# Start-up warm-up and finer first-slice splits for the projections, reordered attention units, and a new division of the final row sums

A Trainium2 kernel in raw Bass, reviewed for correctness before it was run.

## The reference

~~~python
import math
import jax, jax.numpy as jnp
from jax import lax
import numpy as np
D_MODEL = 1024
BATCH = 1
SEQ = 1024
DEPTH = 1
DEC_BATCH = 8
DEC_SEQ = 4
PAST_LEN = 8192
PAGE_SIZE = 128
HEAD_DIM = 64
D_A = D_MODEL // 2
N_HEADS_A = D_A // HEAD_DIM
DILATED_PATTERNS = ((128, 1), (512, 4), (2048, 16))
MAX_WINDOW = max(w for w, _ in DILATED_PATTERNS)
BAND_BLOCK = 128
POOL_WINDOWS = (2, 4, 8, 16)
N_POOL_GROUPS = len(POOL_WINDOWS)
D_B = D_MODEL // 4
POOL_GROUP_DIM = D_B // N_POOL_GROUPS
POOL_BUF = max(POOL_WINDOWS) - 1
D_C = D_MODEL // 4
N_HEADS_C = D_C // HEAD_DIM
N_MEM = 256
D_MIX = D_A + D_B + D_C
D_IN = 3 * D_A + D_B + D_C
SPLITS = (D_A, 2 * D_A, 3 * D_A, 3 * D_A + D_B)
N_EXPERT_GROUPS = 4
EXPERTS_PER_GROUP = 8
TOP_K_INNER = 2
D_EXPERT = D_MODEL // 4
DN_ALPHA = (2.0 * DEPTH) ** 0.25
DN_BETA = (8.0 * DEPTH) ** -0.25
LN_EPS = 1e-5
ATTN_SCALE = HEAD_DIM ** -0.5
kernel_name = "hymba_dilated_pool_hmoe_step"
def alibi_slopes(n):
    return 2.0 ** (-8.0 * jnp.arange(1, n + 1, dtype=jnp.float32) / n)
def layer_norm(x, g, b):
    xf = x.astype(jnp.float32)
    mu = jnp.mean(xf, -1, keepdims=True)
    var = jnp.mean(jnp.square(xf - mu), -1, keepdims=True)
    return ((xf - mu) * lax.rsqrt(var + LN_EPS) * g.astype(jnp.float32) + b.astype(jnp.float32)).astype(x.dtype)
def _heads(t, h):
    return t.reshape(t.shape[:-1] + (h, HEAD_DIM))
def _to_strided(t, d):
    B, S = t.shape[:2]
    rest = t.shape[2:]
    t = jnp.swapaxes(t.reshape((B, S // d, d) + rest), 1, 2)
    return t.reshape((B * d, S // d) + rest)
def _from_strided(t, B, d):
    L = t.shape[1]
    rest = t.shape[2:]
    t = jnp.swapaxes(t.reshape((B, d, L) + rest), 1, 2)
    return t.reshape((B, L * d) + rest)
def _dilated_band_prompt(q, k, v, window, dilation, slopes):
    B = q.shape[0]
    n_steps = window // dilation
    blk = BAND_BLOCK
    qs, ks, vs = _to_strided(q, dilation), _to_strided(k, dilation), _to_strided(v, dilation)
    N, L, H, hd = qs.shape
    nb = -(-L // blk)
    Lp = nb * blk
    qb = jnp.pad(qs, ((0, 0), (0, Lp - L), (0, 0), (0, 0))).reshape(N, nb, blk, H, hd)
    def band(t):
        t = jnp.pad(t, ((0, 0), (blk, Lp - L), (0, 0), (0, 0))).reshape(N, nb + 1, blk, H, hd)
        return jnp.concatenate([t[:, :-1], t[:, 1:]], axis=2)
    kb, vb = band(ks), band(vs)
    s = jnp.einsum('nbqhd,nbkhd->nbhqk', qb, kb).astype(jnp.float32) * ATTN_SCALE
    steps = jnp.arange(blk)[:, None] + blk - jnp.arange(2 * blk)[None, :]
    key_pos = jnp.arange(nb)[:, None] * blk - blk + jnp.arange(2 * blk)[None, :]
    valid = ((steps >= 0) & (steps <= n_steps))[None] & (key_pos >= 0)[:, None, :]
    dist = (steps * dilation).astype(jnp.float32)
    s = s - slopes[:, None, None] * dist[None]
    s = jnp.where(valid[None, :, None], s, -jnp.inf)
    m = jnp.max(s, -1, keepdims=True)
    p = jnp.exp(s - m)
    den = jnp.sum(p, -1)
    o = jnp.einsum('nbhqk,nbkhd->nbqhd', p, vb.astype(jnp.float32)) / jnp.swapaxes(den, 2, 3)[..., None]
    lse = jnp.swapaxes(m[..., 0] + jnp.log(den), 2, 3)
    o = o.reshape(N, Lp, H, hd)[:, :L]
    lse = lse.reshape(N, Lp, H)[:, :L]
    return _from_strided(o, B, dilation), _from_strided(lse, B, dilation)
def _dilated_sample(q, kc, vc, wb, slopes):
    T = q.shape[1]
    outs, lses = [], []
    for window, dil in DILATED_PATTERNS:
        n_steps = window // dil
        i = jnp.arange(n_steps + 1)
        idx = wb + jnp.arange(T)[:, None] - i[None, :] * dil
        valid = idx >= 0
        idxc = jnp.maximum(idx, 0)
        kg, vg = kc[:, idxc], vc[:, idxc]
        s = jnp.einsum('bthd,btnhd->bhtn', q, kg).astype(jnp.float32) * ATTN_SCALE
        s = s - slopes[:, None, None] * (i * dil).astype(jnp.float32)[None, None, :]
        s = jnp.where(valid[None, None], s, -jnp.inf)
        m = jnp.max(s, -1, keepdims=True)
        p = jnp.exp(s - m)
        den = jnp.sum(p, -1)
        o = jnp.einsum('bhtn,btnhd->bthd', p, vg.astype(jnp.float32)) / jnp.swapaxes(den, 1, 2)[..., None]
        outs.append(o)
        lses.append(jnp.swapaxes(m[..., 0] + jnp.log(den), 1, 2))
    return _mix_dilations(outs, lses)
def _mix_dilations(outs, lses):
    w = jax.nn.softmax(jnp.stack(lses), axis=0)
    return jnp.sum(w[..., None] * jnp.stack(outs), axis=0)
def _multi_pool(u, pos, w_pool, pool_scale):
    N, L, _ = u.shape
    uf = u.astype(jnp.float32)
    c = jnp.cumsum(uf, axis=1)
    pooled = []
    for g, w in enumerate(POOL_WINDOWS):
        cg = c[..., g * POOL_GROUP_DIM:(g + 1) * POOL_GROUP_DIM]
        lag = jnp.pad(cg, ((0, 0), (w, 0), (0, 0)))[:, :L]
        cnt = jnp.minimum(w, pos + 1).astype(jnp.float32)
        pooled.append((cg - lag) / cnt[None, :, None])
    diff = jnp.stack(pooled, axis=2) - uf.reshape(N, L, N_POOL_GROUPS, POOL_GROUP_DIM)
    out = jnp.einsum('nlgc,gce->nlge', diff, w_pool.astype(jnp.float32)).reshape(N, L, D_B)
    return out * pool_scale.astype(jnp.float32)
def _mem_attention(q, km, vm):
    s = jnp.einsum('nlhd,nmhd->nhlm', q, km).astype(jnp.float32) * ATTN_SCALE
    p = jax.nn.softmax(s, axis=-1)
    return jnp.einsum('nhlm,nmhd->nlhd', p, vm.astype(jnp.float32))
def _merge(x, attn, pool, memo, w_o):
    lead = x.shape[:2]
    cat = jnp.concatenate([attn.reshape(lead + (D_A,)).astype(x.dtype), pool.astype(x.dtype),
                           memo.reshape(lead + (D_C,)).astype(x.dtype)], axis=-1)
    return cat @ w_o
def _mixer_prompt(x, mem, w_in, w_mem_kv, w_pool, pool_scale, w_o):
    B, S, _ = x.shape
    slopes = alibi_slopes(N_HEADS_A)
    q_a, k_a, v_a, u_b, q_c = jnp.split(x @ w_in, SPLITS, axis=-1)
    q_a, k_a, v_a = _heads(q_a, N_HEADS_A), _heads(k_a, N_HEADS_A), _heads(v_a, N_HEADS_A)
    outs, lses = [], []
    for window, dil in DILATED_PATTERNS:
        o, l = _dilated_band_prompt(q_a, k_a, v_a, window, dil, slopes)
        outs.append(o)
        lses.append(l)
    attn = _mix_dilations(outs, lses)
    pool = _multi_pool(u_b, jnp.arange(S), w_pool, pool_scale)
    km, vm = jnp.split(mem @ w_mem_kv, 2, axis=-1)
    km, vm = _heads(km, N_HEADS_C), _heads(vm, N_HEADS_C)
    memo = _mem_attention(_heads(q_c, N_HEADS_C), km, vm)
    y = _merge(x, attn, pool, memo, w_o)
    wbp = min(MAX_WINDOW, S)
    return y, k_a[:, S - wbp:], v_a[:, S - wbp:], u_b[:, S - POOL_BUF:], km, vm
def _mixer_sample(x, win_k, win_v, pool_buf, mem_k, mem_v, w_in, w_pool, pool_scale, w_o):
    T = x.shape[1]
    wb = win_k.shape[1]
    pb = pool_buf.shape[1]
    slopes = alibi_slopes(N_HEADS_A)
    q_a, k_a, v_a, u_b, q_c = jnp.split(x @ w_in, SPLITS, axis=-1)
    q_a, k_a, v_a = _heads(q_a, N_HEADS_A), _heads(k_a, N_HEADS_A), _heads(v_a, N_HEADS_A)
    kc = jnp.concatenate([win_k.astype(k_a.dtype), k_a], axis=1)
    vc = jnp.concatenate([win_v.astype(v_a.dtype), v_a], axis=1)
    attn = _dilated_sample(q_a, kc, vc, wb, slopes)
    useq = jnp.concatenate([pool_buf.astype(u_b.dtype), u_b], axis=1)
    pos = PAST_LEN - pb + jnp.arange(pb + T)
    pool = _multi_pool(useq, pos, w_pool, pool_scale)[:, pb:]
    memo = _mem_attention(_heads(q_c, N_HEADS_C), mem_k, mem_v)
    y = _merge(x, attn, pool, memo, w_o)
    return y, kc[:, T:], vc[:, T:], useq[:, T:]
def _hier_moe(x, w_r1, b_r1, w_r2, b_r2, w_gate, w_up, w_down):
    p1 = jax.nn.softmax((x @ w_r1).astype(jnp.float32) + b_r1.astype(jnp.float32), axis=-1)
    v1, g_sel = lax.top_k(p1, 1)
    l2 = jnp.einsum('nd,gde->nge', x, w_r2).astype(jnp.float32) + b_r2.astype(jnp.float32)
    l2_sel = jnp.take_along_axis(l2, g_sel[:, :, None], axis=1)[:, 0]
    v2, e_idx = lax.top_k(l2_sel, TOP_K_INNER)
    w2 = jax.nn.softmax(v2, axis=-1)
    inner = jnp.sum(w2[..., None] * jax.nn.one_hot(e_idx, EXPERTS_PER_GROUP, dtype=jnp.float32), axis=1)
    gate = v1[:, 0, None, None] * jax.nn.one_hot(g_sel[:, 0], N_EXPERT_GROUPS, dtype=jnp.float32)[:, :, None] * inner[:, None, :]
    y = jnp.zeros(x.shape, jnp.float32)
    for g in range(N_EXPERT_GROUPS):
        hg = jnp.einsum('nd,edf->nef', x, w_gate[g])
        hu = jnp.einsum('nd,edf->nef', x, w_up[g])
        a = jax.nn.silu(hg) * hu * gate[:, g, :, None].astype(x.dtype)
        y = y + jnp.einsum('nef,efd->nd', a, w_down[g]).astype(jnp.float32)
    return y.astype(x.dtype)
def _post_block(x, mix, ln1_g, ln1_b, ln2_g, ln2_b, w_r1, b_r1, w_r2, b_r2, w_gate, w_up, w_down):
    h1 = layer_norm(DN_ALPHA * x + mix, ln1_g, ln1_b)
    f = _hier_moe(h1.reshape(-1, h1.shape[-1]), w_r1, b_r1, w_r2, b_r2, w_gate, w_up, w_down).reshape(h1.shape)
    return layer_norm(DN_ALPHA * h1 + f, ln2_g, ln2_b)
def setup_inputs(seed: int = 0) -> dict:
    key = jax.random.key(seed)
    ks = jax.random.split(key, 24)
    wb = min(MAX_WINDOW, PAST_LEN)
    nrm = jax.random.normal
    f32 = jnp.float32
    return {
        "x_prompt": nrm(ks[0], (BATCH, SEQ, D_MODEL), f32),
        "x_sample": nrm(ks[1], (DEC_BATCH, DEC_SEQ, D_MODEL), f32),
        "cache_win_k": nrm(ks[2], (DEPTH, DEC_BATCH, wb, N_HEADS_A, HEAD_DIM), f32),
        "cache_win_v": nrm(ks[3], (DEPTH, DEC_BATCH, wb, N_HEADS_A, HEAD_DIM), f32),
        "state_pool": nrm(ks[4], (DEPTH, DEC_BATCH, POOL_BUF, D_B), f32),
        "cache_mem_k": nrm(ks[5], (DEPTH, DEC_BATCH, N_MEM, N_HEADS_C, HEAD_DIM), f32),
        "cache_mem_v": nrm(ks[6], (DEPTH, DEC_BATCH, N_MEM, N_HEADS_C, HEAD_DIM), f32),
        "mem_prompt": nrm(ks[7], (BATCH, N_MEM, D_MODEL), f32),
        "w_in": nrm(ks[8], (DEPTH, D_MODEL, D_IN), f32) * D_MODEL ** -0.5,
        "w_mem_kv": nrm(ks[9], (DEPTH, D_MODEL, 2 * D_C), f32) * D_MODEL ** -0.5,
        "w_pool": nrm(ks[10], (DEPTH, N_POOL_GROUPS, POOL_GROUP_DIM, POOL_GROUP_DIM), f32) * POOL_GROUP_DIM ** -0.5,
        "pool_scale": 1.0 + 0.1 * nrm(ks[11], (DEPTH, D_B), f32),
        "w_o": nrm(ks[12], (DEPTH, D_MIX, D_MODEL), f32) * (D_MIX ** -0.5 * DN_BETA),
        "ln1_g": 1.0 + 0.05 * nrm(ks[13], (DEPTH, D_MODEL), f32),
        "ln1_b": 0.02 * nrm(ks[14], (DEPTH, D_MODEL), f32),
        "ln2_g": 1.0 + 0.05 * nrm(ks[15], (DEPTH, D_MODEL), f32),
        "ln2_b": 0.02 * nrm(ks[16], (DEPTH, D_MODEL), f32),
        "w_r1": nrm(ks[17], (DEPTH, D_MODEL, N_EXPERT_GROUPS), f32) * D_MODEL ** -0.5,
        "b_r1": 0.01 * nrm(ks[18], (DEPTH, N_EXPERT_GROUPS), f32),
        "w_r2": nrm(ks[19], (DEPTH, N_EXPERT_GROUPS, D_MODEL, EXPERTS_PER_GROUP), f32) * D_MODEL ** -0.5,
        "b_r2": 0.01 * nrm(ks[20], (DEPTH, N_EXPERT_GROUPS, EXPERTS_PER_GROUP), f32),
        "w_gate": nrm(ks[21], (DEPTH, N_EXPERT_GROUPS, EXPERTS_PER_GROUP, D_MODEL, D_EXPERT), f32) * D_MODEL ** -0.5,
        "w_up": nrm(ks[22], (DEPTH, N_EXPERT_GROUPS, EXPERTS_PER_GROUP, D_MODEL, D_EXPERT), f32) * D_MODEL ** -0.5,
        "w_down": nrm(ks[23], (DEPTH, N_EXPERT_GROUPS, EXPERTS_PER_GROUP, D_EXPERT, D_MODEL), f32) * (D_EXPERT ** -0.5 * DN_BETA),
    }
def reference(x_prompt, x_sample, cache_win_k, cache_win_v, state_pool, cache_mem_k, cache_mem_v, mem_prompt,
              w_in, w_mem_kv, w_pool, pool_scale, w_o, ln1_g, ln1_b, ln2_g, ln2_b,
              w_r1, b_r1, w_r2, b_r2, w_gate, w_up, w_down):
    h_p, h_s = x_prompt, x_sample
    wk_p, wv_p, pl_p, mk_p, mv_p = [], [], [], [], []
    wk_s, wv_s, pl_s = [], [], []
    for l in range(DEPTH):
        mix_p, k_new, v_new, u_new, km, vm = _mixer_prompt(h_p, mem_prompt, w_in[l], w_mem_kv[l], w_pool[l], pool_scale[l], w_o[l])
        h_p = _post_block(h_p, mix_p, ln1_g[l], ln1_b[l], ln2_g[l], ln2_b[l], w_r1[l], b_r1[l], w_r2[l], b_r2[l], w_gate[l], w_up[l], w_down[l])
        wk_p.append(k_new); wv_p.append(v_new); pl_p.append(u_new); mk_p.append(km); mv_p.append(vm)
        mix_s, kbuf, vbuf, ubuf = _mixer_sample(h_s, cache_win_k[l], cache_win_v[l], state_pool[l], cache_mem_k[l], cache_mem_v[l], w_in[l], w_pool[l], pool_scale[l], w_o[l])
        h_s = _post_block(h_s, mix_s, ln1_g[l], ln1_b[l], ln2_g[l], ln2_b[l], w_r1[l], b_r1[l], w_r2[l], b_r2[l], w_gate[l], w_up[l], w_down[l])
        wk_s.append(kbuf); wv_s.append(vbuf); pl_s.append(ubuf)
    return (h_p, h_s, jnp.stack(wk_p), jnp.stack(wv_p), jnp.stack(pl_p), jnp.stack(mk_p), jnp.stack(mv_p),
            jnp.stack(wk_s), jnp.stack(wv_s), jnp.stack(pl_s))
_drawn_inputs = setup_inputs
def setup_inputs(seed=0):
    import zlib
    import numpy as np
    out = dict(_drawn_inputs(seed))
    spreads = {}
    factors = {'ln2_b': 2.858, 'b_r1': 7.765, 'b_r2': 13.933}
    for name, (base, spread) in spreads.items():
        noise = np.random.default_rng([zlib.crc32(name.encode()), seed]).standard_normal(out[name].shape)
        drawn = base * np.exp(spread * noise) if base else spread * noise
        out[name] = __import__('jax').numpy.asarray(drawn.astype(out[name].dtype))
    for name, factor in factors.items():
        out[name] = (out[name] * factor).astype(out[name].dtype)
    return out
~~~

## The kernel before

This version passed the check below.

Parts that the change does not touch are left out, as marked.

~~~python
from contextlib import ExitStack
import concourse.bass as bass
import numpy as np
from concourse import mybir
F32 = mybir.dt.float32
F32R = mybir.dt.float32r
U32 = mybir.dt.uint32
ALU = mybir.AluOpType
ACT = mybir.ActivationFunctionType
AX = mybir.AxisListType
P = 128
D = 1024
KT = D // P
SEQ = 1024
DB, DT = 8, 4
SMP = DB * DT
TOK = SEQ + SMP
CH = SEQ // P + 1
HD = 64
HA, HC = 8, 4
D_A, D_B, D_C = 512, 256, 256
N_MEM = 256
WB = 2048
PB = 15
PATTERNS = ((128, 1), (512, 4), (2048, 16))
NG, EPG = 4, 8
NE = NG * EPG
DE = 256
ALPHA = 2.0 ** 0.25
EPS = 1e-5
QS = -(HD ** -0.5)
MASKED = 1e30
FAR = [16 * j + t for j in range((WB - 512) // 16) for t in range(DT)]
NEAR = list(range(WB - 512, WB))
ROWS = FAR + NEAR
NK = len(ROWS)
KC = NK // 4
NVT = NK // P
ARENA = 51984
COPIES_PROJ, COPIES_RING = 22, 5
CAP = 112
NPAIR = 2 * TOK
BLOCKS = NPAIR // CAP
# ... lines 44 to 84 left out
def build(nc, I, O):
    ctx = ExitStack()
    with ctx:
        def sem(name):
            return ctx.enter_context(nc.semaphore(name))
        def overlay(name, off, a, b):
            with ExitStack() as place:
                if off:
                    place.enter_context(nc.sbuf_tensor(name + "_before", [P, off], F32))
                t = place.enter_context(nc.sbuf_tensor(name, [P, a * b], F32R))
            return t[:, :].rearrange("p (a b) -> p a b", a=a)
        XH, XL = overlay("x_high", 27024, KT, TOK), overlay("x_low", 18576, KT, TOK)
        WH = [overlay(f"w_high{sl}", 39568 + 8192 * sl, KT, 512) for sl in range(2)]
        WL = [overlay(f"w_low{sl}", 35472 + 8192 * sl, KT, 512) for sl in range(2)]
        WOH, WOL = overlay("wo_high", 0, KT, D), overlay("wo_low", 27024, KT, D)
        CATH, CATL = overlay("cat_high", 8448, 1, KT * TOK)[:, 0], overlay("cat_low", 35472, 1, KT * TOK)[:, 0]
        GU_AT, GUH_AT = (8448, 18576, 37520, 27024), (22672, 4096)
        GUH = [overlay(f"gu_high{s}", GUH_AT[s], KT, 2 * DE) for s in range(2)]
        GUL = [overlay(f"gu_low{s}", GU_AT[s], KT, 2 * DE) for s in range(4)]
        XGH = [overlay(f"xg_high{s}", (33168, 16896)[s], KT, CAP) for s in range(2)]
        XGL = [overlay(f"xg_low{s}", (34064, 14592)[s], KT, CAP) for s in range(2)]
        arenas = [(lo, hi, ctx.enter_context(nc.sbuf_tensor(name, [P, hi - lo], F32))) for name, lo, hi in
                  (("front", 0, 18576), ("middle", 18576, 27024), ("back", 27024, ARENA))]
        PS = ctx.enter_context(nc.psum_tensor("psum", [P, 8 * 512], F32))
        CS = ctx.enter_context(nc.sbuf_tensor("consts", [P, 4 * P + 34 + 2 * CH], F32))
        ST = ctx.enter_context(nc.sbuf_tensor("stats", [P, 420], F32))
        h1_d = nc.dram_tensor("h1_d", [TOK, D], F32, kind="Internal").ap()
        pair_d = nc.dram_tensor("pair_d", [NPAIR, D], F32, kind="Internal").ap()
# ... lines 113 to 128 left out
        QT, KTT, QC, UH = at(0, 4, TOK), at(4224, 4, TOK), at(8448, 2, TOK), 16
        V = at(10560, CH, D_A)
        KM, VM = at(15168, 2, N_MEM), at(15680, 2, D_C)
        UP = at(16192, 2, UH + SEQ)
        US = at(16192 + 2 * (UH + SEQ), 2, DB, PB + DT)
        USF = at(16192 + 2 * (UH + SEQ), 2 * DB, PB + DT)
        SS = at(16192, 2, 960)
        CAT = at(18576, KT, TOK)
        PA, PBUF = at(18576 + 6 * TOK, 2, UH + SEQ), at(18576 + 2 * TOK, 2, UH + SEQ)
        XF, WF = at(18576, KT, TOK), [at(35472 + 8192 * s, KT, 512) for s in range(2)]
        MT = at(39568, KT, N_MEM)
        RING = [27024, 27024 + 4096]
        SP = [at(x, 1024) for x in (35472, 36496, 37520, 38544, 41616, 42640)]
        PTB = [at(39568 + 512 * s, 4, P) for s in range(4)]
        PTS = at(18576 + 6 * TOK, 2, 8, P)
        TB = [[at(43664 + 2048 * a + 1024 * b, 1024) for b in range(2)] for a in range(2)]
        QBD = at(47760, 2, 4, 4, 32)
        QBM = at(48784, 2, DB, 32)
        PMS, PTM = at(49296, N_MEM), at(49552, 2, P)
        SBIAS = at(49808, 960)
        KN = at(51280, 512)
        OA = at(51280, 512)
        SA, SBF = at(27024 + 3584, 2, DB, PB + DT), at(31120 + 3584, 2, DB, PB + DT)
        WO = at(27024, KT, D)
        H1 = at(35472, CH, D)
        GB = at(44688, 2, D)
        XR = [at(46736 + D * s, D) for s in range(2)]
        H1T = at(50832, KT, P)
        WRT = at(16896, KT, 36)
        GUF = [at(x, KT, 2 * DE) for x in GU_AT]
        WD = [at(x, 2, D) for x in (12544, 41616, 44688, 46736, 48784)]
        XG = [at(x, D) for x in (31120, 32144, 50832, 35472, 36496)]
        SIL = [at(256 * s, DE) for s in range(2)]
        ACTV = [at(512 + 256 * s, DE) for s in range(2)]
        AT = [at(3072 + 256 * s, 2, P) for s in range(2)]
        YS = [at(1024 + D * s, D) for s in range(2)]
        OXGT, OSIL = at(20624, KT, P), at(8192, 2, P)
        GB2 = at(37520, 2, D)
        YP = [at(off, 2, D) for off in (18576, 20624, 22672, 24720, 27024, 29072, 31120, 33168, 44688)]
        RF = [at(2048 + D * c, D) for c in range(CH)]
        SPARE = at(11264, D)
        MN, DEN, RD = ST[:, 0:96], ST[:, 96:192], ST[:, 192:288]
        SMN, SDEN, SRD = ST[:, 288:291], ST[:, 291:294], ST[:, 294:297]
        BN = ST[:, 300:300 + 24].rearrange("p (c s) -> p c s", c=2)
        MV = ST[:, 330:330 + 4 * CH].rearrange("p (c s) -> p c s", c=CH)
        MV2 = ST[:, 370:370 + 4 * CH].rearrange("p (c s) -> p c s", c=CH)
        EPSC = ST[:, 297:298]
        PSC = ST[:, 298:300]
        WPL2 = ctx.enter_context(nc.sbuf_tensor("w_pool2", [P, 2, 64], F32))
        RT = ctx.enter_context(nc.sbuf_tensor("routing", [P, 72], F32))
        FLAG = at(35300, 1).bitcast(U32)
        CNT, NB = at(35301, NE), at(35333, NE)
        EB = at(35365, BLOCKS).bitcast(U32)
        OPOS, OVAL = at(15872 + 512, 2, CH), at(15872 + 530, 2, CH, 4)
        OLF, OLI = at(16500, 4), at(16504, 2).bitcast(U32)
        OPRE = [at(16510, NE), at(16542, NE)]
        OTMP = at(18576, BLOCKS, NE)
# ... lines 186 to 199 left out
        s_xp, s_xe, s_sexp, s_smin, s_srd = sem("s_xp"), sem("s_xe"), sem("s_sexp"), sem("s_smin"), sem("s_srd")
        s_dve, s_pl, s_qb, s_wol, s_wor = (sem(n) for n in ("s_dve", "s_pl", "s_qb", "s_wol", "s_wor"))
        s_wo = [sem(f"s_wo{i}") for i in range(2)]
        s_gb, s_mix, s_r, s_mv, s_t = (sem(n) for n in ("s_gb", "s_mix", "s_r", "s_mv", "s_t"))
# ... lines 204 to 220 left out
        s_zero, s_ysum, s_vsum, s_root = (sem(n) for n in ("s_zero", "s_ysum", "s_vsum", "s_root"))
        s_f1, s_mean2, s_sq2, s_std2, s_fo = (sem(n) for n in ("s_f1", "s_mean2", "s_sq2", "s_std2", "s_fo"))
        s_out = sem("s_out")
        o_pos, o_eb, o_oh, o_ohx, o_idx = (sem(n) for n in ("o_pos", "o_eb", "o_oh", "o_ohx", "o_idx"))
        o_free = sem("o_free")
        o_w, o_g, o_s = sem("o_w"), sem("o_g"), sem("o_s")
        o_tp, o_xgt, o_gu, o_sil, o_at, o_y, o_yd = (sem(n) for n in
                                                           ("o_tp", "o_xgt", "o_gu", "o_sil", "o_at", "o_y", "o_yd"))
        block = ctx.enter_context(nc.Block())
        OWN_SUM = (0, 1, 4, 8)
        PE_SUM = [c for c in range(CH) if c not in OWN_SUM]
        def row_sum(c):
            if c in OWN_SUM:
                return YP[c][:, 0, :]
            j = PE_SUM.index(c)
            return PS[:, 1024 * (j % 4):1024 * (j % 4) + 1024]
        def summed(eng, c):
            if c in PE_SUM:
                eng.wait_ge(s_ysum, PE_SUM.index(c) + 1)
            else:
                eng.wait_ge(s_vsum, OWN_SUM.index(c) + 1)
        def overflow(eng):
            eng.wait_ge(s_flag, 1)
# ... lines 244 to 246 left out
        W_G = {"q": 0, "k": 1, "v": 2, "u": 3, "m": 4}
        W_SLOT = [0, 1, 0, 1, 0]
        proj = []
        def parts(high, low, *ix):
            return tuple(t[(slice(None),) + ix] for t in (high, low))
        def proj_tile(dest3, grp, col):
            sl = W_SLOT[W_G[grp]]
            return [(d, lambda k, c=col, sl=sl: parts(WH[sl], WL[sl], k, slice(c, c + P)),
                     lambda k, a=a, n=n: parts(XH, XL, k, slice(a, a + n)), W_G[grp], s, P, n)
                    for d, a, n, s in dest3]
        W3 = TOK // 3
        for dest, grp, scale in ((QT, "q", QS), (KTT, "k", 1.0)):
            for m in range(4):
                proj += proj_tile([(dest[:, m, a:a + W3], a, W3, scale) for a in range(0, TOK, W3)], grp, m * P)
        for c in range(CH):
            proj.append((V[0:rows(c), c, :], lambda k, c=c: parts(XH, XL, k, slice(c * P, c * P + rows(c))),
                         lambda k: parts(WH[0], WL[0], k, slice(0, 512)), W_G["v"], 1.0, rows(c), 512))
        for m in range(2):
            proj += proj_tile([(QC[:, m, a:a + W3], a, W3, QS) for a in range(0, TOK, W3)], "u", D_B + m * P)
        for m in range(2):
            proj += proj_tile([(UP[:, m, UH:UH + W3], 0, W3, 1.0), (UP[:, m, UH + W3:UH + 2 * W3], W3, W3, 1.0),
                               ((UP[:, m, UH + 2 * W3:UH + SEQ], US[:, m, :, PB:PB + DT]), 2 * W3, W3, 1.0)], "u", m * P)
        n_x = len(proj)
        for m in range(2):
            proj.append((KM[:, m, :], lambda k, m=m: WF[0][:, k, m * P:m * P + P], lambda k: MT[:, k, :], W_G["m"], 1.0, P, N_MEM))
        for m in range(2):
            proj.append((VM[:, m, :], lambda k, m=m: MT[:, k, m * P:m * P + P], lambda k: WF[0][:, k, 256:512], W_G["m"], 1.0, P, N_MEM))
        NPROJ = len(proj)
        last_of = {g: max(n for n, t in enumerate(proj) if t[3] == g) for g in range(5)}
        def proj_out(n, copy):
            d, _, _, _, _, m, w = proj[n]
            src = bank(n % 8)[0:m, 0:w]
            if isinstance(d, tuple):
                copy(d[0], src[:, 0:w - SMP])
                return copy(d[1], src[:, w - SMP:w].rearrange("p (b t) -> p b t", t=DT))
            return copy(d, src)
        def proj_done(eng, n):
            eng.wait_ge(s_pe_d, n // 2 + 1)
            if n >= 1:
                eng.wait_ge(s_pe_a, (n + 1) // 2)
        splits = []
        for k in range(KT):
            splits += [(s_xk[k], 32, XF[:, k, :], XH[:, k, :], XL[:, k, :]),
                       (s_xk[k], 32, WF[0][:, k, :], WH[0][:, k, :], WL[0][:, k, :])]
        for g in (1, 2, 3):
            sl = W_SLOT[g]
            splits += [(s_w[g], 16) + tuple(t[sl][:, k:k + 2, :] for t in (WF, WH, WL)) for k in range(0, KT, 2)]
        splits_of = {0: range(0, 2 * KT), 1: range(2 * KT, 2 * KT + 4), 2: range(2 * KT + 4, 2 * KT + 8), 3: range(2 * KT + 8, 2 * KT + 12)}
        def rounded_part(act, j):
            load, count, full, high, _ = splits[j]
            act.wait_ge(load, count)
            nc.scalar.copy(high, full).then_inc(s_hi, 1)
        def rest(dve, j):
            _, _, full, high, low = splits[j]
            dve.wait_ge(s_hi, j + 1)
            nc.vector.tensor_tensor(low, full, high.bitcast(F32), ALU.subtract).then_inc(s_lo, 1)
        def splits_after(n):
            for g in (2, 3):
                q = n // 2 - (last_of[g - 2] // 2 + 1)
                if 0 <= q < 4:
                    return [splits_of[g][q]]
            return []
        def wo_parts(k):
            return WO[:, k, :], WOH[:, k, :], WOL[:, k, :]
        def cat_parts(c):
            m = rows(c)
            blocks = (t[:, D * c:D * c + KT * m].rearrange("p (k n) -> p k n", k=KT) for t in (CATH, CATL))
            return (CAT[:, :, c * P:c * P + m],) + tuple(blocks)
        WO_SPLIT_AT = {40: 0, 42: 1, 44: 2, 46: 3}
        WO_EARLY = len(WO_SPLIT_AT)
        units = [("w", hp, i) for hp in range(4) for i in range(8)] + [("c", hp, i) for hp in range(2) for i in range(8)]
        NU, W_UNITS = len(units), 32
        items = []
        unit_items = []
        for u, (kind, hp, i) in enumerate(units):
            nb = i + 1 if kind == "w" else 2
            unit_items.append(list(range(len(items), len(items) + (nb + 1) // 2)))
            items += [(u, list(range(b0, min(b0 + 2, nb))), nb) for b0 in range(0, nb, 2)]
        NI = len(items)
        on_act = [units[u][0] == "w" or n % 2 == 1 for n, (u, _, _) in enumerate(items)]
        copied = [sum(on_act[m] == on_act[n] for m in range(n + 1)) for n in range(NI)]
        def item_done(eng, n):
# ... lines 329 to 337 left out
        for j, e in enumerate(sample_steps):
            extra[32 - len(sample_steps) + j].append(e)
        extra[32].append(("ms",))
        extra[34].append(("mt",))
# ... lines 342 to 345 left out
        xbank = {e: 6 + (u + 1) % 2 for u in range(-1, NU) for e in extra[u]}
        x_before = [sum(len(extra[w]) for w in range(-1, u)) for u in range(NU)]
        ring_user = [e for e in xlist if e[0] in ("ss", "pv", "ms", "mpv")]
        ring_no = {e: n for n, e in enumerate(ring_user)}
# ... lines 350 to 356 left out
        def score_at(u, s):
            return 1024 * (u // 2 % 2) + 512 * s + 256 * (u % 2) if units[u][0] == "c" else 1024 * s
        def to_score(u):
            return [u + 2] if u < W_UNITS - 2 else [v for v in (u + 2, u + 3) if v < NU and u % 2 == 0]
        def to_exp(u):
# ... lines 362 to 395 left out
        RE = [at(17920 + CH * NE * k, CH, NE) for k in range(2)]
        RVT = [at(17184 + CH * NE * k, CH, NE) for k in range(2)]
        RVG = [at(15488 + CH * NE * k, CH, NE) for k in range(2)]
        RX = at(16064, CH, NE)
        RM, RMP = ([ST[:, NE * n:NE * n + NE] for n in r] for r in (range(0, 2), range(2, 5)))
        LX, RL, RS, DOWN = (ST[:, NE * n:NE * n + NE] for n in range(5, 9))
        ONCE = at(51856, P)
        L1 = ONCE[:, 0:CH * NG].rearrange("p (c g) -> p c g", c=CH)
        m1, p1, v1, v2, r1, r2, W2 = (ONCE[:, CH * n:CH * n + CH] for n in range(4, 11))
        TOPG = ONCE[:, 100:104]
        OH = [at(48784 + P * n, P) for n in range(16)] + [at(8192 + P * n, P) for n in range(2)]
        OOH = [at(50832 + P * s, P) for s in range(4)]
        IDX = at(34960, 3 * NE).bitcast(U32)
        IDF = at(35056, 3 * NE)
# ... lines 410 to 414 left out
        GS = IDF[:, 2 * NE:3 * NE]
# ... lines 416 to 420 left out
        def _(sp):
            xv = I["xT"].rearrange("(k p) n -> p k n", p=P)
            wv = I["w_in"]
            for k in range(KT):
                sp.dma_start(XF[:, k, :], xv[:, k, :]).then_inc(s_xk[k], 16)
                sp.dma_start(WF[0][:, k, :], wv[0][:, k, :]).then_inc(s_xk[k], 16)
                if k == 1:
                    sp.dma_start(CS[:, :], I["c_small"]).then_inc(s_const, 16)
            sp.dma_start(WF[1], wv[1]).then_inc(s_w[1], 16)
            sp.dma_start(USF[:, :, 0:PB], I["stateT"]).then_inc(s_state, 16)
            sp.dma_start(WPL2[:, :, :], I["w_pool"].rearrange("(m h) c e -> (h c) m e", h=2)).then_inc(s_state, 16)
# ... lines 432 to 444 left out
            for n, e in enumerate(ring_user):
# ... lines 446 to 458 left out
                if n == 1:
# ... lines 460 to 470 left out
                    for b in range(DB):
                        sp.dma_start(O["win_k_s"][b, WB - DT:WB, :], KN[DT * b:DT * b + DT, :]).then_inc(s_store, 16)
                    for c in range(COPIES_PROJ, COPIES_PROJ + COPIES_RING):
                        copy_cache(c)
# ... lines 475 to 490 left out
            for c in range(CH):
# ... lines 492 to 505 left out
                if c == 6:
                    sp.wait_ge(s_lo, len(splits) + CH)
                    for half in range(2):
                        load_gu(sp, 1, half)
# ... lines 510 to 560 left out
        def _(pe):
            def mm(out, lhsT, rhs, start, stop):
                return nc.tensor.matmul(out, lhsT, rhs, start=start, stop=stop, skip_group_check=True)
            def product(n, k):
                _, lt, rh, g, _, m, w = proj[n]
                out, l, r = bank(n % 8)[0:m, 0:w], lt(k), rh(k)
                if g == 4:
                    return mm(out, l, r, k == 0, k == KT - 1)
                mm(out, l[0], r[0], k == 0, False)
                mm(out, l[0], r[1], False, False)
                return mm(out, l[1], r[0], False, k == KT - 1)
            for k in range(KT):
                pe.wait_ge(s_lo, 2 * k + 2)
                for n in range(8):
                    last = product(n, k)
                    if k == KT - 1:
                        last.then_inc(s_proj, 1)
            for n in range(8, NPROJ):
                g = proj[n][3]
                if 1 <= g < 4:
                    pe.wait_ge(s_lo, splits_of[g][-1] + 1)
                if g == 4:
                    pe.wait_ge(s_w[4], 16)
                    pe.wait_ge(s_mem, 16)
# ... lines 585 to 590 left out
            def scores(u):
                kind, hp, i = units[u]
                if u and units[u - 1][0] == "w":
                    pe.wait_ge(s_min, 2 * u)
                if u >= W_UNITS + 4 and u % 2 == 0:
                    pe.wait_ge(s_exp, 2 * (u - 2))
                width = P * (i + 1) if kind == "w" else N_MEM
                for a in range(0, width, 512):
                    w = min(512, width - a)
                    for s in range(2):
                        h = slice(64 * s, 64 * s + 64)
                        q = (QT if kind == "w" else QC)[h, hp, i * P:i * P + P]
                        k = (KTT if kind == "w" else KM)[h, hp, a:a + w]
                        o = score_at(u, s) + a
                        last = mm(PS[:, o:o + w], q, k, True, True)
                        if a + w == width:
                            last.then_inc(s_S, 1)
# ... lines 608 to 724 left out
            def mix(c, n, ks):
                if n == 0 and c >= 2 and ks[0] == 0:
                    pe.wait_ge(s_r, c - 1)
                m = rows(c)
                pe.wait_ge(s_lo, len(splits) + c + 1)
                o = PS[0:m, 1024 * (c % 2) + 512 * n:1024 * (c % 2) + 512 * n + 512]
                for k in ks:
# ... lines 732 to 743 left out
            def h1_transposes(c):
                pe.wait_ge(s_h1, c + 1)
                m = rows(c)
                for hf in range(2):
                    if c >= 1:
                        pe.wait_ge(s_hte, 2 * (c - 1) + hf + 1)
                    for j in range(4):
                        k = 4 * hf + j
                        last = nc.tensor.transpose(bank(4 + hf)[:, j * P:j * P + m], H1[0:m, c, k * P:k * P + P], ident[0:m, 0:m])
                    last.then_inc(s_ht, 1)
            def router(c):
# ... lines 755 to 763 left out
            def rank(c):
# ... lines 765 to 768 left out
                o = ranks(c)
                mm(o, tri[0:m, 0:m], RM[c % 2][0:m, :], True, False)
                mm(o, ones[:, 0:m], RMP[c % 3], False, True).then_inc(s_rank, 1)
            def positions(c):
                m = rows(c)
                pe.wait_ge(s_oh, 2 * c + 1)
                mm(bank(2)[:, 0:NE], OH[2 * c][0:m, :], RVT[0][0:m, c, :], c == 0, c == CH - 1)
                pe.wait_ge(s_oh, 2 * c + 2)
                mm(bank(2)[:, 0:2 * NE].rearrange("p (a e) -> p a e", a=2), OH[2 * c + 1][0:m, :],
                   RVT[1][0:m, c, :].unsqueeze(1).broadcast_to([m, 2, NE]), False, c == CH - 1).then_inc(s_ohx, 1)
            def gates(c):
                m = rows(c)
                for k in range(2):
                    last = mm(bank(7)[:, 320:320 + NE], OH[2 * c + k][0:m, :], RVG[k][0:m, c, :],
                              c == 0 and k == 0, c == CH - 1 and k == 1)
                return last
            def busy(out, n):
                for _ in range(n):
                    mm(out, ident, CS[:, 0:4 * P], True, True)
            first, second = range(0, 2), range(2, KT)
            for c in range(CH):
                mix(c, 0, first)
                if c >= 2:
                    rank(c - 2)
                mix(c, 0, second)
                if c:
                    h1_transposes(c - 1)
                mix(c, 1, first)
                if c:
                    router(c - 1)
                mix(c, 1, second)
            rank(CH - 2)
            pe.wait_ge(s_r, CH - 1)
            for c in range(CH - 2):
                positions(c)
            pe.wait_ge(s_hte, 2 * (CH - 1))
            busy(bank(4), 4)
            h1_transposes(CH - 1)
            router(CH - 1)
            positions(CH - 2)
            pe.wait_ge(s_gv, 1)
            for c in range(CH - 1):
                gates(c)
            rank(CH - 1)
            positions(CH - 1)
            counts = bank(7)[:, CH * NE:CH * NE + NE]
            mm(counts, ones, RMP[(CH - 1) % 3], False, False)
            mm(counts, ones[0:SMP, :], RM[(CH - 1) % 2][0:SMP, :], False, True)
            busy(bank(4), 4)
            pe.wait_ge(s_gv, 2)
            gates(CH - 1).then_inc(s_gs, 1)
            def gather_transposes(e):
                pe.wait_ge(s_gx[e % 5], 16 * (e // 5 + 1))
                if e:
                    pe.wait_ge(s_xl, 2 * e)
                for hf in range(2):
                    for j in range(4):
                        k = 4 * hf + j
                        last = nc.tensor.transpose(bank(hf)[:, j * P:j * P + CAP], XG[e % 5][0:CAP, k * P:k * P + P], ident[0:CAP, 0:CAP])
                    last.then_inc(s_tp, 1)
            def gate_up(e):
# ... lines 830 to 842 left out
            def active_transposes(e):
# ... lines 844 to 846 left out
                for f in range(2):
                    last = nc.tensor.transpose(bank(6)[:, f * P:f * P + CAP], ACTV[e % 2][0:CAP, f * P:f * P + P], ident[0:CAP, 0:CAP])
                last.then_inc(s_tt, 1)
            def down(e):
# ... lines 851 to 867 left out
            with overflow(pe):
                pe.wait_ge(s_yd, 2 * NE)
                with pe.Fori(0, BLOCKS) as b:
# ... lines 871 to 874 left out
                    for hf in range(2):
                        for j in range(4):
                            k = 4 * hf + j
                            last = nc.tensor.transpose(bank(hf)[:, j * P:j * P + P], XG[0][:, k * P:k * P + P], ident)
                        last.then_inc(o_tp, 1)
                    pe.wait_ge(o_w, b * 32 + 32)
# ... lines 881 to 884 left out
                    last.then_inc(o_gu, 1)
                    pe.wait_ge(o_at, b + 1)
                    for n in range(2):
                        for f in range(2):
                            last = mm(bank(4 + n), AT[0][:, f, :], WD[0][:, f, 512 * n:512 * n + 512], f == 0, f == 1)
                    last.then_inc(o_y, 1)
            with pe.Else():
                pe.nop()
            pe.wait_ge(s_yd, 2 * NE)
            busy(bank(6), 14)
            for j, c in enumerate(PE_SUM):
                m = rows(c)
                pe.wait_ge(s_yp[c], 16)
                if j >= 4:
                    pe.wait_ge(s_f1, PE_SUM[j - 4] + 1)
                for n in range(2):
                    o = row_sum(c)[0:m, 512 * n:512 * n + 512]
                    mm(o, ident[0:m, 0:m], YP[c][0:m, 0, 512 * n:512 * n + 512], True, False)
                    last = mm(o, ident[0:m, 0:m], YP[c][0:m, 1, 512 * n:512 * n + 512], False, True)
                last.then_inc(s_ysum, 1)
        @block.scalar
        def _(act):
            for j in range(splits_of[1][-1] + 1):
                rounded_part(act, j)
            for n in range(1, NPROJ, 2):
# ... lines 910 to 917 left out
            def exps(u, s):
                kind, hp, i = units[u]
                w = P * (i + 1) if kind == "w" else N_MEM
                x = 2 * u + s
# ... lines 922 to 978 left out
            def cat_rounded(c):
                act.wait_ge(s_OB, NU)
                act.wait_ge(s_xe, len(xlist))
                full, high, _ = cat_parts(c)
                nc.scalar.copy(high, full).then_inc(s_hi, 1)
# ... lines 984 to 1011 left out
            for c in range(CH):
# ... lines 1013 to 1015 left out
                if c == CH - 1:
                    act.wait_ge(s_lo, len(splits) + CH)
                    weights_rounded(0)
                    nc.scalar.activation(MV2[:, 0, 3:4], EPSC, ACT.Exp).then_inc(s_root, 1)
# ... lines 1020 to 1072 left out
                nc.scalar.activation(SPARE[0:m, :], r, ACT.Identity, scale=-1.0 / D, accum_out=mu).then_inc(s_mean2, 1)
                act.wait_ge(s_mean2, c + 1)
                nc.scalar.activation(SPARE[0:m, :], r, ACT.Square, bias=mu, accum_out=sq).then_inc(s_sq2, 1)
                act.wait_ge(s_sq2, c + 1)
                nc.scalar.activation(std, sq, ACT.Sqrt, scale=ALPHA ** 2 / 4 / D, bias=EPSC[0:m, :]).then_inc(s_std2, 1)
        @block.vector
        def _(dve):
            step = Steps(dve, s_dve)
            V_ = nc.vector
            step(V_.memset(EPSC, EPS))
            step(V_.memset(UP[:, :, 0:UH], 0.0))
            for j in range(splits_of[1][-1] + 1):
                rest(dve, j)
            for n in range(0, NPROJ, 2):
                dve.wait_ge(s_proj, n + 1)
                proj_out(n, lambda to, src: V_.tensor_scalar(to, src, proj[n][4], None, ALU.mult)).then_inc(s_pe_d, 1)
                for j in splits_after(n):
                    rest(dve, j)
            proj_done(dve, NPROJ - 1)
            def mins(u, s):
                kind, hp, i = units[u]
                x = 2 * u + s
                ps = PS[:, score_at(u, s):]
# ... lines 1096 to 1112 left out
            def divided(u, s):
                kind, hp, i = units[u]
                w = P * (i + 1) if kind == "w" else N_MEM
                x = 2 * u + s
# ... lines 1117 to 1137 left out
            def x_out(e):
# ... lines 1139 to 1141 left out
                if e[0] == "knew":
                    V_.tensor_copy(KN[0:SMP, :], bx[0:SMP, :]).then_inc(s_xe, 1)
                elif e[0] == "pool":
                    if e[1] < 4:
                        t, hf = e[1] // 2, e[1] % 2
                        V_.tensor_scalar(CAT[:, 4 + t, 512 * hf:512 * hf + 512], bx, PSC[:, t:t + 1], None, ALU.mult).then_inc(s_xe, 1)
                    else:
                        step(V_.tensor_scalar(CAT[:, 4, SEQ:TOK], bx[:, 0:SMP], PSC[:, 0:1], None, ALU.mult))
                        V_.tensor_scalar(CAT[:, 5, SEQ:TOK], bx[:, SMP:2 * SMP], PSC[:, 1:2], None, ALU.mult).then_inc(s_xe, 1)
                elif e[0] == "ss":
                    g, kc = e[1] // 4, e[1] % 4
# ... lines 1153 to 1176 left out
                elif e[0] == "ot":
                    g = e[1]
                    for hp in range(4):
                        for s in range(2):
                            r = slice(64 * s, 64 * s + 64)
                            last = V_.tensor_copy(CAT[r, hp, SEQ + 16 * g:SEQ + 16 * g + 16].rearrange("p (b t) -> p b t", t=DT),
                                                  bx[r, hp * P:hp * P + P].rearrange("p (b h t) -> p b h t", b=4, t=DT)[:, :, 2 * hp + s, :])
# ... lines 1184 to 1193 left out
                else:
                    for o in range(2):
                        for hp in range(2):
                            for s in range(2):
                                r = slice(64 * s, 64 * s + 64)
                                last = V_.tensor_copy(
                                    CAT[r, 6 + hp, SEQ:TOK].rearrange("p (j o t) -> p o j t", o=2, t=DT)[:, o],
                                    bx[r, (2 * o + hp) * P:(2 * o + hp) * P + P].rearrange("p (j o h t) -> p o h j t", j=4, o=2, t=DT)[:, o, 2 * hp + s])
                    last.then_inc(s_xe, 1)
# ... lines 1203 to 1205 left out
            for u in range(2):
                for s in range(2):
                    mins(u, s)
            for s in range(2):
                divided(0, s)
            for u in range(NU):
                for e in pending:
                    normalise(*e)
                pending.clear()
                mine = unit_items[u]
                if u >= W_UNITS:
                    for s in range(2):
                        if u + 1 < NU:
                            divided(u + 1, s)
                    evac(mine[0])
                    for v in to_score(u):
                        for s in range(2):
                            mins(v, s)
                    mine = []
                for j, n in enumerate(mine):
                    evac(n)
                    for v in to_score(u):
                        for s in range(2):
                            if j == min(2 * s, len(mine) - 1):
                                mins(v, s)
                    for s in range(2):
                        if u + 1 < NU and j == min(2 * s + 1, len(mine) - 1):
                            divided(u + 1, s)
                for e in extra[u]:
                    x_out(e)
            def cat_rest(c):
                full, high, low = cat_parts(c)
                dve.wait_ge(s_hi, len(splits) + (KT if c else WO_EARLY) + c + 1)
                V_.tensor_tensor(low, full, high.bitcast(F32), ALU.subtract).then_inc(s_lo, 1)
            cat_rest(0)
            for k in range(WO_EARLY, KT):
                full, high, low = wo_parts(k)
                dve.wait_ge(s_hi, len(splits) + 1 + k + 1)
                V_.tensor_tensor(low, full, high.bitcast(F32), ALU.subtract).then_inc(s_wor, 1)
            for c in range(1, 4):
# ... lines 1246 to 1396 left out
            with overflow(dve):
# ... lines 1398 to 1430 left out
                with dve.Fori(0, BLOCKS) as b:
# ... lines 1432 to 1450 left out
                    for n in range(2):
                        h = slice(512 * n, 512 * n + 512)
                        V_.scalar_tensor_tensor(YS[0][:, h], bank(4 + n), OLF[:, 2:3], XG[0][:, h], ALU.mult, ALU.add).then_inc(o_yd, 1)
            with dve.Else():
# ... lines 1455 to 1462 left out
            for c in range(CH):
                if c + 1 in OWN_SUM:
                    own_sum(c + 1)
                normalised(c)
        @block.gpsimd
        def _(pool):
            step = Steps(pool, s_pl)
            G = nc.gpsimd
            wv = I["w_in"]
            proj_done(pool, last_of[0])
            G.dma_start(WF[0], wv[2]).then_inc(s_w[2], 16)
            proj_done(pool, last_of[1])
            G.dma_start(WF[1], wv[3]).then_inc(s_w[3], 16)
            proj_done(pool, last_of[2])
            G.dma_start(WF[0], I["w_mem_kv"]).then_inc(s_w[4], 16)
            G.dma_start(MT, I["memT"]).then_inc(s_mem, 16)
            proj_done(pool, n_x - 1)
            pool.wait_ge(s_state, 48)
            pool.wait_ge(s_dve, 2)
            pool.wait_ge(s_const, 16)
            def sums(u, a, b, n, ap):
                step(G.tensor_tensor(ap(a, 0, 1, n), ap(u, 0, 1, n), ap(u, 0, 0, n - 1), ALU.add))
                step(G.tensor_tensor(ap(b, 0, 3, n), ap(a, 0, 3, n), ap(a, 0, 1, n - 2), ALU.add))
                step(G.tensor_tensor(ap(a, 1, 7, n), ap(b, 1, 7, n), ap(b, 1, 3, n - 4), ALU.add))
                step(G.tensor_tensor(ap(b, 1, 15, n), ap(a, 1, 15, n), ap(a, 1, 7, n - 8), ALU.add))
            def prompt_ap(x, t0, lo, hi):
                return x[:, t0:2, lo:hi]
            def sample_ap(x, t0, lo, hi):
# ... lines 1491 to 1493 left out
            for t in range(2):
                for g in range(2):
                    r = slice(64 * g, 64 * g + 64)
                    src = (PA, PBUF)[g]
                    step(G.tensor_tensor(PA[r, t, UH:UH + 16], src[r, t, UH:UH + 16], pool_inv[r, t, 0:16], ALU.mult))
# ... lines 1499 to 1502 left out
            for t in range(2):
                for g in range(2):
                    r = slice(64 * g, 64 * g + 64)
                    src = (SA, SBF)[g]
                    step(G.tensor_scalar(SA[r, t, :, PB:PB + DT], src[r, t, :, PB:PB + DT], pool_inv[r, t, 16:17], None, ALU.mult))
# ... lines 1508 to 1510 left out
            for g in range(2):
                for hp in range(4):
                    for s in range(2):
                        r = slice(64 * s, 64 * s + 64)
                        step(G.tensor_copy(QBD[r, g, hp, :, (2 * hp + s) * DT:(2 * hp + s) * DT + DT],
                                           QT[r, hp, SEQ + 16 * g:SEQ + 16 * g + 16].rearrange("p (b t) -> p b t", t=DT)))
# ... lines 1517 to 1524 left out
            for k in range(WO_EARLY):
                full, high, low = wo_parts(k)
                pool.wait_ge(s_hi, len(splits) + k + 1)
                G.tensor_tensor(low, full, high.bitcast(F32), ALU.subtract).then_inc(s_wol, 1)
                pool.wait_ge(s_wol, k + 1)
# ... lines 1530 to 1576 left out
_OUT = {"y": (TOK, D), "kT": (D_A, SEQ), "v": (SEQ, D_A), "uT": (D_B, PB), "kmT": (D_C, N_MEM), "vm": (N_MEM, D_C),
# ... lines 1578 to 1607 left out
def kernel(**inputs):
# ... lines 1609 to 1612 left out
    ins = {n: nc.dram_tensor(n, a.shape, F32, kind="ExternalInput").ap() for n, a in arrays.items()}
    outs = {n: nc.dram_tensor("out_" + n, s, F32, kind="ExternalOutput").ap() for n, s in _OUT.items()}
# ... lines 1615 to 1618 left out
~~~

## The change

The change keeps the tensor engine warm and starts it earlier. Three dummy matmuls on a zeroed scratch tile run while the first loads arrive, and the first input slice is split into three column parts so that each projection tile starts when its own columns are ready. Window attention units now alternate short and long query blocks so that the engines stay balanced, and the memory-attention units take their minima before the division and the evacuation. At the end, five chunks instead of four are summed off the tensor engine, and the numbers of filler matmuls are retuned.

~~~diff
--- before.py
+++ after.py
@@ -226,9 +226,9 @@
         o_w, o_g, o_s = sem("o_w"), sem("o_g"), sem("o_s")
         o_tp, o_xgt, o_gu, o_sil, o_at, o_y, o_yd = (sem(n) for n in
                                                            ("o_tp", "o_xgt", "o_gu", "o_sil", "o_at", "o_y", "o_yd"))
         block = ctx.enter_context(nc.Block())
-        OWN_SUM = (0, 1, 4, 8)
+        OWN_SUM = (0, 1, 2, 5, 8)
         PE_SUM = [c for c in range(CH) if c not in OWN_SUM]
         def row_sum(c):
             if c in OWN_SUM:
                 return YP[c][:, 0, :]
@@ -285,14 +285,16 @@
             if n >= 1:
                 eng.wait_ge(s_pe_a, (n + 1) // 2)
         splits = []
         for k in range(KT):
-            splits += [(s_xk[k], 32, XF[:, k, :], XH[:, k, :], XL[:, k, :]),
-                       (s_xk[k], 32, WF[0][:, k, :], WH[0][:, k, :], WL[0][:, k, :])]
+            columns = [slice(a, a + W3) for a in range(0, TOK, W3)] if k == 0 else [slice(0, TOK)]
+            splits += [(s_xk[k], 32, WF[0][:, k, :], WH[0][:, k, :], WL[0][:, k, :])]
+            splits += [(s_xk[k], 32) + tuple(t[:, k, a] for t in (XF, XH, XL)) for a in columns]
+        n_first = len(splits)
         for g in (1, 2, 3):
             sl = W_SLOT[g]
             splits += [(s_w[g], 16) + tuple(t[sl][:, k:k + 2, :] for t in (WF, WH, WL)) for k in range(0, KT, 2)]
-        splits_of = {0: range(0, 2 * KT), 1: range(2 * KT, 2 * KT + 4), 2: range(2 * KT + 4, 2 * KT + 8), 3: range(2 * KT + 8, 2 * KT + 12)}
+        splits_of = {g: range(n_first + 4 * (g - 1), n_first + 4 * g) for g in (1, 2, 3)}
         def rounded_part(act, j):
             load, count, full, high, _ = splits[j]
             act.wait_ge(load, count)
             nc.scalar.copy(high, full).then_inc(s_hi, 1)
@@ -313,9 +315,9 @@
             blocks = (t[:, D * c:D * c + KT * m].rearrange("p (k n) -> p k n", k=KT) for t in (CATH, CATL))
             return (CAT[:, :, c * P:c * P + m],) + tuple(blocks)
         WO_SPLIT_AT = {40: 0, 42: 1, 44: 2, 46: 3}
         WO_EARLY = len(WO_SPLIT_AT)
-        units = [("w", hp, i) for hp in range(4) for i in range(8)] + [("c", hp, i) for hp in range(2) for i in range(8)]
+        units = [("w", hp, i) for hp in range(4) for i in (0, 7, 1, 6, 2, 5, 3, 4)] + [("c", hp, i) for hp in range(2) for i in range(8)]
         NU, W_UNITS = len(units), 32
         items = []
         unit_items = []
         for u, (kind, hp, i) in enumerate(units):
@@ -568,11 +570,16 @@
                     return mm(out, l, r, k == 0, k == KT - 1)
                 mm(out, l[0], r[0], k == 0, False)
                 mm(out, l[0], r[1], False, False)
                 return mm(out, l[1], r[0], False, k == KT - 1)
+            def busy(out, a, b, n):
+                for _ in range(n):
+                    mm(out, a, b, True, True)
+            pe.wait_ge(s_dve, 1)
+            busy(bank(7), KN[:, 0:P], KN, 3)
             for k in range(KT):
-                pe.wait_ge(s_lo, 2 * k + 2)
                 for n in range(8):
+                    pe.wait_ge(s_lo, 2 + n % 3 if k == 0 else 2 * k + 4)
                     last = product(n, k)
                     if k == KT - 1:
                         last.then_inc(s_proj, 1)
             for n in range(8, NPROJ):
@@ -781,11 +788,8 @@
                 for k in range(2):
                     last = mm(bank(7)[:, 320:320 + NE], OH[2 * c + k][0:m, :], RVG[k][0:m, c, :],
                               c == 0 and k == 0, c == CH - 1 and k == 1)
                 return last
-            def busy(out, n):
-                for _ in range(n):
-                    mm(out, ident, CS[:, 0:4 * P], True, True)
             first, second = range(0, 2), range(2, KT)
             for c in range(CH):
                 mix(c, 0, first)
                 if c >= 2:
@@ -801,9 +805,9 @@
             pe.wait_ge(s_r, CH - 1)
             for c in range(CH - 2):
                 positions(c)
             pe.wait_ge(s_hte, 2 * (CH - 1))
-            busy(bank(4), 4)
+            busy(bank(4), ident, CS[:, 0:4 * P], 4)
             h1_transposes(CH - 1)
             router(CH - 1)
             positions(CH - 2)
             pe.wait_ge(s_gv, 1)
@@ -813,9 +817,9 @@
             positions(CH - 1)
             counts = bank(7)[:, CH * NE:CH * NE + NE]
             mm(counts, ones, RMP[(CH - 1) % 3], False, False)
             mm(counts, ones[0:SMP, :], RM[(CH - 1) % 2][0:SMP, :], False, True)
-            busy(bank(4), 4)
+            busy(bank(4), ident, CS[:, 0:4 * P], 3)
             pe.wait_ge(s_gv, 2)
             gates(CH - 1).then_inc(s_gs, 1)
             def gather_transposes(e):
                 pe.wait_ge(s_gx[e % 5], 16 * (e // 5 + 1))
@@ -890,9 +894,9 @@
                     last.then_inc(o_y, 1)
             with pe.Else():
                 pe.nop()
             pe.wait_ge(s_yd, 2 * NE)
-            busy(bank(6), 14)
+            busy(bank(6), ident, CS[:, 0:4 * P], 20)
             for j, c in enumerate(PE_SUM):
                 m = rows(c)
                 pe.wait_ge(s_yp[c], 16)
                 if j >= 4:
@@ -1078,8 +1082,9 @@
         @block.vector
         def _(dve):
             step = Steps(dve, s_dve)
             V_ = nc.vector
+            step(V_.memset(KN, 0.0))
             step(V_.memset(EPSC, EPS))
             step(V_.memset(UP[:, :, 0:UH], 0.0))
             for j in range(splits_of[1][-1] + 1):
                 rest(dve, j)
@@ -1213,15 +1218,15 @@
                     normalise(*e)
                 pending.clear()
                 mine = unit_items[u]
                 if u >= W_UNITS:
+                    for v in to_score(u):
+                        for s in range(2):
+                            mins(v, s)
                     for s in range(2):
                         if u + 1 < NU:
                             divided(u + 1, s)
                     evac(mine[0])
-                    for v in to_score(u):
-                        for s in range(2):
-                            mins(v, s)
                     mine = []
                 for j, n in enumerate(mine):
                     evac(n)
                     for v in to_score(u):
@@ -1477,9 +1482,9 @@
             G.dma_start(WF[0], I["w_mem_kv"]).then_inc(s_w[4], 16)
             G.dma_start(MT, I["memT"]).then_inc(s_mem, 16)
             proj_done(pool, n_x - 1)
             pool.wait_ge(s_state, 48)
-            pool.wait_ge(s_dve, 2)
+            pool.wait_ge(s_dve, 3)
             pool.wait_ge(s_const, 16)
             def sums(u, a, b, n, ap):
                 step(G.tensor_tensor(ap(a, 0, 1, n), ap(u, 0, 1, n), ap(u, 0, 0, n - 1), ALU.add))
                 step(G.tensor_tensor(ap(b, 0, 3, n), ap(a, 0, 3, n), ap(a, 0, 1, n - 2), ALU.add))
~~~

## The check

The check is the build for the chip, then a run in the instruction-level simulator with its race detector on. The run must end, and the outputs must be finite and agree with the reference within bounds. The ways it can end:

A. it passes
B. a data race: two accesses to the same memory (SBUF, PSUM or DRAM) that nothing orders, a PSUM bank conflict among them
C. a semaphore race: a wait that different increments can meet, or an increment or clear that is not ordered with a wait and can change what the wait sees
D. deadlock or hang: instructions wait on each other for ever, whether the build finds the cycle, the simulator stops, or the run times out
E. NaN or inf turns up in an output or on the way
F. wrong values: finite, but they differ from the reference by more than the check allows
G. a read of memory that was never written or still holds another tile's data, or an access out of bounds
H. the build refuses the kernel: no space, an operand or instruction that the hardware rules do not allow, or a check of the builder such as low-precision accumulation
I. the chip stops the program with an error

## The review, before the run

**Split counts.** Slice k = 0 now gives four splits (W, then three X column parts), and each later k gives two. After slice k, `s_lo` is therefore 2k + 4, which is what the PE waits for. At k = 0 the wait is `2 + n % 3`. The first eight tiles run through the columns 0, 352 and 704 in turn, so n % 3 is exactly the column part needed. `n_first` is 18 and groups 1 to 3 hold splits 18–21, 22–25 and 26–29. Visible later waits use `len(splits)`, so they follow. Safe.

**`s_dve`.** One more step comes first, so the pool's wait moves from 2 to 3. The PE's `wait_ge(s_dve, 1)` covers exactly the memset of `KN`. Safe among the visible waits.

**PSUM bank 7 at the start.** The warm-up writes it, then product n = 7 overwrites it with start=True at k = 0. Both run on the PE in order. Safe.

**Final sums.** `PE_SUM` becomes [3, 4, 6, 7], four chunks in four bank pairs, so the `j >= 4` reuse wait is no longer needed. `own_sum` is called for 1, 2, 5 and 8 inside the loop, in the order in which `summed` counts them. Safe, taking the hidden call for chunk 0 as unchanged.

**Unit order.** The eight blocks of each head pair stay contiguous. `scores(u)` waits for `s_min >= 2*u` whatever the widths, and the item lists are derived from `units`. The item sizes now run 1, 4, 1, 4, 2, 3, 2, 3. A cycle would need PE code that is not shown.

**Minima before division in the memory units.** `mins(u+2)` needs `scores(u+2)`. That waits for exps only up to unit u−1, which DVE already needed for earlier divisions. This deadlocks only if the PE places P·V of unit u, or the transposes of u+1, ahead of those scores. The window path already takes minima before divisions, so this is probably fine.

**The scratch tile `KN`.** This place deserves the least trust.
- `KN = at(51280, 512)` covers words 51280–51791.
- `WH[1]` is `overlay("w_high1", 39568 + 8192, KT, 512)`, words 47760–51855. Its k = 6 row is 50832–51343 and its k = 7 row is 51344–51855, so `KN` lies wholly inside these two rows.
- Previously the first visible write of `KN` was the `knew` step, after the projections. Now DVE writes it with `step(V_.memset(KN, 0.0))`, and the PE reads it in `busy(bank(7), KN[:, 0:P], KN, 3)`.
- ACT writes the same bytes in split 21 (group 1, k = 6:8) through `nc.scalar.copy(high, full)`.

What orders that ACT write after the memset and after the PE reads? `rounded_part` waits only for `act.wait_ge(load, count)`, here `s_w[1] >= 16`. That DMA is issued by SP after other loads, with no wait on PE or DVE. ACT runs splits 0–21 before its projection loop, and none of them waits for `s_dve`, `s_lo` or `s_proj`. The DVE's wait on `s_hi` orders ACT before DVE, which is the wrong direction.

Both the write after the PE's read and the write after DVE's memset are therefore unordered. In time they lie far apart: the warm-up should end within several microseconds, while ACT first needs about 6 MB of loads. The values would come out right, but a detector that follows semaphores does not accept distance in time. The Trainium skill's architecture page likewise says that engines synchronise only through semaphores.

The repair would be a scratch tile that nobody writes early, or an ACT wait on a PE semaphore before split 21.

**Numerics and reads.** The zero products are overwritten, and the memset precedes the PE's read. No new uninitialised read or NaN source is visible.

Chances: A 0.17, B 0.67, C 0.02, D 0.06, E 0.01, F 0.03, G 0.02, H 0.02, I 0.00.

Forecast: B.

## The result

The version failed with a data race.

~~~text
RaceCondition: Single-core race (core 0)
WRITE(w_high1) without proper synchronization with prior op READ(back) which is PE instruction #3, but this WRITE is only synchronized with PE instructions through #0.
Prior Instruction I-562 :  PE Matmult out=[dt.float32@psum_set+3584:[[4096, 128], [1, 512]]] in=[dt.float32@back_set+24256:[[24960, 128], [1, 512]], dt.float32@back_set+24256:[[24960, 128], [1, 128]]] start_tensor_calc=True stop_tensor_calc=True tile_size=(128, 128) tile_position=(0, 0) 
Current Instruction I-6133 : ACT TensorCopy wait:S[s_w1]>=16 out=[dt.float32r@w_high1_set+3072:[[4096, 128], [1, 1024]]] in=[dt.float32@back_set+19712:[[24960, 128], [1, 1024]]]  update:S[s_hi]++1
~~~

## The repair

A later version passed the same check. Against the failing version:

~~~diff
--- before.py
+++ after.py
@@ -569,19 +569,19 @@
                 if g == 4:
                     return mm(out, l, r, k == 0, k == KT - 1)
                 mm(out, l[0], r[0], k == 0, False)
                 mm(out, l[0], r[1], False, False)
                 return mm(out, l[1], r[0], False, k == KT - 1)
             def busy(out, a, b, n):
                 for _ in range(n):
                     mm(out, a, b, True, True)
             pe.wait_ge(s_dve, 1)
-            busy(bank(7), KN[:, 0:P], KN, 3)
+            busy(bank(7)[:, 0:P], at(51856, P), at(51856, P), 12)
             for k in range(KT):
                 for n in range(8):
                     pe.wait_ge(s_lo, 2 + n % 3 if k == 0 else 2 * k + 4)
                     last = product(n, k)
                     if k == KT - 1:
                         last.then_inc(s_proj, 1)
             for n in range(8, NPROJ):
                 g = proj[n][3]
                 if 1 <= g < 4:
@@ -1077,19 +1077,19 @@
                 nc.scalar.activation(SPARE[0:m, :], r, ACT.Identity, scale=-1.0 / D, accum_out=mu).then_inc(s_mean2, 1)
                 act.wait_ge(s_mean2, c + 1)
                 nc.scalar.activation(SPARE[0:m, :], r, ACT.Square, bias=mu, accum_out=sq).then_inc(s_sq2, 1)
                 act.wait_ge(s_sq2, c + 1)
                 nc.scalar.activation(std, sq, ACT.Sqrt, scale=ALPHA ** 2 / 4 / D, bias=EPSC[0:m, :]).then_inc(s_std2, 1)
         @block.vector
         def _(dve):
             step = Steps(dve, s_dve)
             V_ = nc.vector
-            step(V_.memset(KN, 0.0))
+            step(V_.memset(at(51856, P), 0.0))
             step(V_.memset(EPSC, EPS))
             step(V_.memset(UP[:, :, 0:UH], 0.0))
             for j in range(splits_of[1][-1] + 1):
                 rest(dve, j)
             for n in range(0, NPROJ, 2):
                 dve.wait_ge(s_proj, n + 1)
                 proj_out(n, lambda to, src: V_.tensor_scalar(to, src, proj[n][4], None, ALU.mult)).then_inc(s_pe_d, 1)
                 for j in splits_after(n):
                     rest(dve, j)
~~~

## Which parts matter

Each of these was run through the same check:

- only the part of the repair at lines 578 to 578 (from `busy(bank(7), KN[:, 0:P], KN, 3)`) of the failing version: read memory that it had not written, or went out of bounds ("RuntimeError: Attempt to read data for sbuf tensor back (id: 47) accessed memory that's uninitialized")
- only the part of the repair at lines 1086 to 1086 (from `step(V_.memset(KN, 0.0))`) of the failing version: read memory that it had not written, or went out of bounds ("RuntimeError: Attempt to read data for sbuf tensor back (id: 47) accessed memory that's uninitialized")

## Why

**The two accesses.** The change turns `KN` into scratch for the start: `step(V_.memset(KN, 0.0))` on DVE and `busy(bank(7), KN[:, 0:P], KN, 3)` on PE. `KN = at(51280, 512)` covers words 51280–51791. `WH[1]`, the overlay `w_high1`, starts at 39568 + 8192 = 47760 and holds 8 × 512 words, so it ends at 51855. `KN` lies inside its rows k = 6 and 7, words 50832–51855.

The message agrees with this. "back" begins at word 27024, and 27024 + 24256 = 51280, the start of `KN`. The matmul's output offset 3584 is 7 × 512, which is bank 7. The ACT write goes to `w_high1` + 3072 = 50832 for 1024 words, which is `WH[1]` at k = 6:8. Its source is "back" + 19712 = 46736, which is `WF[1]` at k = 6. This is the last split of group 1, j = 21.

**The missing order.** The PE read follows the memset through `pe.wait_ge(s_dve, 1)`. Nothing holds the ACT write until the PE has read. `rounded_part` waits only with `act.wait_ge(load, count)`, and the message shows that wait as `S[s_w1]>=16`. The visible SP code issues that load with no wait on PE. ACT runs splits 0 to 21 before its projection loop, so nothing in its stream so far depends on PE. Hence the tool finds the write synchronised with PE instructions only "through #0", while the read is PE instruction #3.

Before the change, the first write of `KN` in the lines shown was the `knew` step in `x_out`, after the projections. The overlap with `w_high1` did no harm then.

**The repair.** Both users move to `at(51856, P)`, words 51856–51983. `WH[1]` ends at 51855 and the arena at 51983, so the scratch lies just past the weights. Of the tiles shown, only `ONCE`, in the later routing, shares these words. The early ACT writes no longer touch the scratch, so the conflict is removed and not merely hidden from the checker.

The two lines belong together, and the partial runs show it. With only the PE line, the matmuls read 51856 onward while the memset still clears `KN`. With only the memset line, the matmuls read `KN`, which nothing has written yet. Both runs ended in "accessed memory that's uninitialized".

The output becomes `bank(7)[:, 0:P]` because the moving operand is now 128 columns wide. The count of 12 keeps the streamed columns at 12 × 128 = 3 × 512 = 1536. It has no part in the ordering.

The splits, the unit order, the minima and the final sums are unchanged in the version that passed, so they did not cause the failure.

**Not settled.** DVE's memset and the same ACT write are also unordered in the code shown, since ACT waits on nothing from DVE there. The tool stopped at the PE read and names only that pair. The partial runs stopped earlier for another reason. An ACT wait on a PE semaphore before split 21 should also order the accesses, since PE itself waits for the memset; this was not run.

## On a chip

Probably no harm in practice: the warm-up products are not used, since the start=True product in bank 7 overwrites the columns that are read out. Before split 21 ACT needs all of X and two weight slices, about 8.5 MB, or nearly 20 µs at the 435 GB/s fabric ceiling on the Trainium skill's DMA page, while the memset is the first step of its engine. Only a memset delayed past that write could zero part of the rounded weights; this is reasoned from the code and that page, with no chip run shown.

## The review in hindsight

The review forecast B and found the same pair of accesses that the tool named. The deciding step was placing `KN` in words 51280–51791 and `WH[1]` in 47760–51855, and then asking what ACT waits for before split 21. The answer, that `rounded_part` waits only for the load's semaphore, is what the message reports with `S[s_w1]>=16`. Its first suggested repair, a scratch tile that nobody writes early, is the kind that passed.

One number is loose. "ACT first needs about 6 MB of loads" counts X and the first weight slice only. Split 21 also needs `WF[1]`, so the total is about 8.5 MB, which makes the distance in time larger and leaves the conclusion as it was. The review also called the memset pair unordered. The code supports that, but the tool reported only the PE read.

## What to carry to other kernels

When a tile of a hand-laid arena gets an earlier first use, work out its word range and compare it with every overlay that is in use at that time or is written later, under whatever name. For each overlap between two compute engines, find the semaphore wait or barrier on the later engine that proves the earlier access finished; a wait on the later engine's own load proves nothing about the other engine's reads unless the engine that issued that load was itself ordered after them. When scratch moves, move the line that fills it and the line that reads it together, since either one alone read memory that was never written here.
